# A change to a kernel

A Trainium2 kernel in Tile. Each change is traced through the code before it is run; then its result is given, and at the end why.

## The inputs

From the reference program:

~~~python
D_MODEL = 1024
BATCH = 1
SEQ = 1024
DEPTH = 1
N_MEM = 256
EPS = 1e-6
MIX_WIDTH = D_MODEL
ATTN_WIDTH = MIX_WIDTH // 2
ATTN_HEAD_DIM = 64
ATTN_Q_HEADS = ATTN_WIDTH // ATTN_HEAD_DIM
ATTN_KV_HEADS = ATTN_Q_HEADS // 4
ATTN_KV_WIDTH = ATTN_KV_HEADS * ATTN_HEAD_DIM
WINDOW = 128
BLOCK = 128
HGRN_WIDTH = MIX_WIDTH - ATTN_WIDTH
HGRN_VAL_DIM = 128
HGRN_HEADS = HGRN_WIDTH // HGRN_VAL_DIM
HGRN_KEY_DIM = 128
HGRN_FDIM = HGRN_HEADS * HGRN_KEY_DIM
CHUNK = 64
IN_SPLITS = (ATTN_WIDTH, ATTN_KV_WIDTH, ATTN_KV_WIDTH, HGRN_FDIM, HGRN_FDIM, HGRN_WIDTH, HGRN_WIDTH)
IN_PROJ_WIDTH = sum(IN_SPLITS)
CA_HEADS = 4
CA_HEAD_DIM = D_MODEL // CA_HEADS
CA_WIDTH = CA_HEADS * CA_HEAD_DIM
D_FF = 2816
CONV_WIDTH = 3
kernel_name = "hybrid_swa_sink_hgrn2_memxattn_convffn"
_first_inputs = setup_inputs
_narrow_inputs = setup_inputs
~~~

The reference program's inputs, by name, type and shape:

~~~text
x: float32 [1, 1024, 1024]
mem: float32 [1, 256, 1024]
mix_pre_norm: float32 [1, 1024]
w_in: float32 [1, 1024, 2816]
attn_sinks: float32 [1, 8]
hgrn_lb_logits: float32 [2, 512]
hgrn_out_norm: float32 [1, 128]
w_out: float32 [1, 1024, 1024]
mix_post_norm: float32 [1, 1024]
ca_pre_norm: float32 [1, 1024]
mem_norm: float32 [1, 1024]
ca_wq: float32 [1, 1024, 1024]
ca_wk: float32 [1, 1024, 1024]
ca_wv: float32 [1, 1024, 1024]
ca_wo: float32 [1, 1024, 1024]
ca_post_norm: float32 [1, 1024]
ffn_pre_norm: float32 [1, 1024]
ffn_w_up: float32 [1, 1024, 5632]
ffn_conv_w: float32 [1, 3, 5632]
ffn_conv_b: float32 [1, 5632]
ffn_w_down: float32 [1, 2816, 1024]
ffn_post_norm: float32 [1, 1024]
~~~

## The kernel

This version passes the check below.

~~~python
from contextlib import ExitStack
import numpy as np
import concourse.bass as bass
import concourse.tile as tile
from concourse import mybir
from concourse._compat import with_exitstack
F32 = mybir.dt.float32
F32R = mybir.dt.float32r
U8 = mybir.dt.uint8
AF = mybir.ActivationFunctionType
ALU = mybir.AluOpType
AX = mybir.AxisListType
PSUM = bass.MemoryType.PSUM
DRAM = bass.MemoryType.DRAM
P = 128
T = 1024
D = 1024
NM = 256
NB = T // P
KD = D // P
DFF = 2816
NF = DFF // P
EPS = 1e-6
NEG = -1e30
LEVELS = (1, 2, 4, 8, 16)
C_QA, C_KA, C_VA, C_QH, C_FH, C_IH, C_GH = 0, 512, 640, 768, 1280, 1792, 2304
@with_exitstack
def tile_layer(ctx: ExitStack, tc: tile.TileContext, a: dict, out: bass.AP):
    nc = tc.nc
    pe, act, dve, pool, sp = nc.tensor, nc.scalar, nc.vector, nc.gpsimd, nc.sync
    cpool = ctx.enter_context(tc.tile_pool(name="cpool", bufs=1))
    up = ctx.enter_context(tc.tile_pool(name="up", bufs=43))
    hs = ctx.enter_context(tc.tile_pool(name="hs", bufs=3))
    hh = ctx.enter_context(tc.tile_pool(name="hh", bufs=3))
    st = ctx.enter_context(tc.tile_pool(name="st", bufs=4))
    pj_pool = ctx.enter_context(tc.tile_pool(name="pj", bufs=2, space=PSUM))
    sm_pool = ctx.enter_context(tc.tile_pool(name="sm", bufs=4, space=PSUM))
    dram = ctx.enter_context(tc.tile_pool(name="dram", bufs=1, space=DRAM))
    count = [0]
    def nm(s):
        count[0] += 1
        return f"{s}_{count[0]}"
    def U(s, shape=(P, 1024), dt=F32):
        return up.tile(list(shape), dt, tag="u", name=nm(s))
    def HS(s, shape=(P, 1024), dt=F32):
        return hs.tile(list(shape), dt, tag="hs", name=nm(s))
    def HH(s, shape=(P, 1024), dt=F32):
        return hh.tile(list(shape), dt, tag="hh", name=nm(s))
    def ST(s, n):
        return st.tile([P, n], F32, tag=f"{s}{n}", name=nm(s))
    def PJ(s, shape=(P, 1024)):
        return pj_pool.tile(list(shape), F32, tag="pj", name=nm(s))
    def SM(s, shape=(P, 512)):
        return sm_pool.tile(list(shape), F32, tag="sm", name=nm(s))
    def split(src, hi, lo, eng=dve):
        act.copy(hi, src)
        eng.tensor_tensor(lo, src, hi.bitcast(F32), op=ALU.subtract)
    def split_u(src, s, shape=(P, 1024), eng=dve):
        hi, lo = U(s + "h", shape, F32R), U(s + "l", shape, F32R)
        split(src, hi, lo, eng)
        return hi, lo
    def rstd(ss, n=1, eps=EPS):
        r = ST("rstd", n)
        pool.tensor_scalar(r, ss, eps, None, op0=ALU.add)
        pool.tensor_tensor(r, r, mhalf[:, :n], op=ALU.pow)
        return r
    def mean_sq(src, junk):
        ss = ST("ss", 1)
        act.activation(junk, src, AF.Square, scale=1.0 / 32, accum_out=ss)
        return ss
    def bcast_row(v, s, alloc):
        t = alloc(s)
        sp.dma_start(t, v.rearrange("(a n) -> a n", a=1).to_broadcast([P, D]))
        return t
    late = tc.keep_in_program_order
    ident = cpool.tile([P, P], F32, name="ident")
    dve.memset(ident, 0.0)
    pool.affine_select(out=ident, in_=ident, compare_op=ALU.not_equal, fill=1.0,
                       base=0, pattern=[[-1, P]], channel_multiplier=1)
    mhalf = cpool.tile([P, 8], F32, name="mhalf")
    dve.memset(mhalf, -0.5)
    def load_x(tb, alloc):
        t = alloc("x")
        sp.dma_start(t, a["x"][tb * P:(tb + 1) * P, :])
        return t
    def tok_norm(xt, wrow, h):
        r = rstd(mean_sq(xt, h if h is not xt else U("sq")))
        dve.scalar_tensor_tensor(h, xt, r[:, 0:1], wrow, op0=ALU.mult, op1=ALU.mult)
        return h
    def new_half(s):
        return [(U(s + "h", (P, 2, 512), F32R), U(s + "l", (P, 2, 512), F32R)) for _ in range(4)]
    def turn_block(h, dst, b):
        for g in range(2):
            ps = SM("tp", (P, 4, P))
            for i in range(4):
                ft = g * 4 + i
                pe.transpose(ps[:, i, :], h[:, ft * P:(ft + 1) * P], ident)
            for i in range(2):
                hi, lo = dst[2 * g + i]
                c = slice(b * P, (b + 1) * P)
                split(ps[:, 2 * i:2 * i + 2, :], hi[:, :, c], lo[:, :, c])
    w_in, w_out, w_up, w_dn = a["w_in"], a["w_out"], a["ffn_w_up"], a["ffn_w_down"]
    def cols(w, *cs):
        return ("cols", [(w, c, n) for c, n in cs])
    def rows(w, *rs):
        return ("rows", [(w, r, n) for r, n in rs])
    order = [cols(w_in, (C_KA, P)), ("wide", [(w_in, C_VA, P), (w_in, C_IH, P)])]
    for j in range(4):
        order.append(cols(w_in, (C_QA + 64 * j, 64), (C_QA + 256 + 64 * j, 64)))
        if j == 1:
            order.append(("wide", [(w_in, C_IH + P, 2 * P)]))
        if j == 3:
            order.append(cols(w_in, (C_IH + 3 * P, P)))
        order += [cols(w_in, (c + P * j, P)) for c in (C_GH, C_QH, C_FH)]
    order += [cols(a["ca_wk"], (P * i, P)) for i in range(KD)]
    for k in range(KD):
        order.append(cols(a["ca_wv"], (P * k, P)))
        order.append(rows(w_out, (64 * k, 64), (256 + 64 * k, 64)) if k < 4 else rows(w_out, (P * k, P)))
    for h in range(4):
        order += [("wq", (q, h)) for q in range(2)]
    order += [rows(a["ca_wo"], (P * k, P)) for k in range(KD)]
    ups = [[cols(w_up, (P * j, P)), cols(w_up, (DFF + P * j, P))] for j in range(NF)]
    order += ups[0] + ups[1]
    groups = [(g, g + 1) for g in range(0, NF - 4, 2)] + [tuple(range(NF - 4, NF))]
    for i, g in enumerate(groups):
        for j in groups[i + 1] if i + 1 < len(groups) else ():
            order += ups[j]
        order += [rows(w_dn, (P * j, P)) for j in g]
    loaded, ready, taken = [], [], [0]
    def load_next():
        kind, arg = order[len(loaded)]
        if kind == "rows":
            t, o = (HS if arg[0][0] is a["ca_wo"] else U)("w"), 0
            for w, r, n in arg:
                sp.dma_start(t[o:o + n], w[r:r + n, :])
                o += n
        elif kind == "cols":
            t, o = U("w", (P, KD, P)), 0
            for w, c, n in arg:
                sp.dma_start(t[:, :, o:o + n], w[:, c:c + n].rearrange("(k p) n -> p k n", p=P))
                o += n
        elif kind == "wide":
            t = [U("w", (P, 4, 256)) for _ in range(2)]
            for i in range(2):
                o = 0
                for w, c, n in arg:
                    sp.dma_start(t[i][:, :, o:o + n], w[512 * i:512 * i + 512, c:c + n]
                                 .rearrange("(k p) n -> p k n", p=P))
                    o += n
        else:
            q, h = arg
            t = U("w", (P, 4, NM))
            sp.dma_start(t, a["ca_wq"][q * 512:(q + 1) * 512, h * NM:(h + 1) * NM]
                         .rearrange("(k p) n -> p k n", p=P))
        loaded.append(t)
    def ahead(la, sa):
        while len(loaded) < min(taken[0] + la, len(order)):
            load_next()
        while len(ready) < min(taken[0] + sa, len(order)):
            n = len(ready)
            t, (kind, arg) = loaded[n], order[n]
            loaded[n] = None
            if kind == "wide":
                t = [split_u(t[i], "w", (P, 4, 256)) for i in range(2)]
            elif kind != "wq":
                t = split_u(t, "w", (P, KD, P) if kind == "cols" else (P, 1024),
                            pool if arg[0][0] is a["ca_wo"] else dve)
            ready.append(t)
    def weight(la=3, sa=1):
        taken[0] += 1
        ahead(la, 0)
        ahead(0, sa)
        r = ready[taken[0] - 1]
        ready[taken[0] - 1] = None
        return r
    def feat_part(ps, wp, hts, t0, n):
        whi, wlo = wp
        half, c = t0 // 512, t0 % 512
        m = 0
        for k in range(KD):
            hhi, hlo = hts[half][k // 2]
            for l, r in ((whi, hhi), (whi, hlo), (wlo, hhi)):
                pe.matmul(ps[:, t0:t0 + n], l[:, k, :], r[:, k % 2, c:c + n],
                          start=(m == 0), stop=(m == 23))
                m += 1
    def feat(ps, wp, hts):
        whi, wlo = wp
        for k in range(KD):
            for j, (l, sel) in enumerate(((whi, 0), (whi, 1), (wlo, 0))):
                for half in range(2):
                    pe.matmul(ps[:, half * 512:(half + 1) * 512], l[:, k, :],
                              hts[half][k // 2][sel][:, k % 2, :],
                              start=(k == 0 and j == 0), stop=(k == KD - 1 and j == 2))
    def to_tokens(src, s):
        dst = U(s, (P, NB, P))
        ps = PJ("tt", (P, NB, P))
        for b in range(NB):
            pe.transpose(ps[:, b, :], src[:, b * P:(b + 1) * P], ident)
        act.copy(dst, ps)
        return dst
    def wide_block(ps, wp, hts, tb):
        half, c = tb // 4, (tb % 4) * P
        m = 0
        for k in range(KD):
            hhi, hlo = hts[half][k // 2]
            whi, wlo = wp[k // 4]
            for l, r in ((hhi, whi), (hhi, wlo), (hlo, whi)):
                pe.matmul(ps[:, tb % 4, :], l[:, k % 2, c:c + P], r[:, k % 4, :],
                          start=(m == 0), stop=(m == 23))
                m += 1
    hT = [new_half("hT"), new_half("hT")]
    xs = [load_x(0, U)]
    wrow = bcast_row(a["mix_pre_norm"], "wmix", U)
    xs += [load_x(1, U)]
    load_next()
    xs += [load_x(tb, U) for tb in range(2, 4)]
    load_next()
    xs += [load_x(tb, U) for tb in range(4, 8)]
    ps_k = PJ("pk")
    va, vh0 = U("va", (P, NB, P)), U("vh", (P, NB, P))
    for tb in range(2):
        tok_norm(xs[tb], wrow, xs[tb])
    for q in range(4):
        for tb in (2 * q, 2 * q + 1):
            turn_block(xs[tb], hT[tb // 4], tb % 4)
        if q == 0:
            first = [weight(2, 0), weight(3, 0)]
        if q < 3:
            for tb in (2 * q + 2, 2 * q + 3):
                tok_norm(xs[tb], wrow, xs[tb])
        else:
            ahead(3, 1)
        feat_part(ps_k, first[0], hT, q * 256, 256)
        if q % 2 == 0:
            ps_v = PJ("pv", (P, 4, 256))
        for tb in (2 * q, 2 * q + 1):
            wide_block(ps_v, first[1], hT, tb)
        if q % 2 == 1:
            act.copy(va[:, 2 * q - 2:2 * q + 2, :], ps_v[:, :, :P])
            act.copy(vh0[:, 2 * q - 2:2 * q + 2, :], ps_v[:, :, P:])
    pv1 = HH("pv1", (P, 2, P))
    par = cpool.tile([P, 192], F32, name="par")
    late(sp.dma_start(pv1[0:1, 0, :], a["hgrn_out_norm"].rearrange("(r n) -> r n", n=P)))
    late(sp.dma_start(pv1[1:9, 0, :], a["hgrn_lb_logits"].rearrange("l (r n) -> (l r) n", n=P)))
    late(sp.dma_start(pv1[9:53, 0, :], a["ffn_conv_b"].rearrange("(r n) -> r n", n=P)))
    late(sp.dma_start(pv1[53:97, 0, :], a["ffn_conv_w"][0].rearrange("(r n) -> r n", n=P)))
    late(sp.dma_start(pv1[0:44, 1, :], a["ffn_conv_w"][1].rearrange("(r n) -> r n", n=P)))
    late(sp.dma_start(pv1[44:88, 1, :], a["ffn_conv_w"][2].rearrange("(r n) -> r n", n=P)))
    pst = SM("pst")
    pe.transpose(pst[:, 0:97], pv1[:97, 0, :], ident[:97, :97])
    pe.transpose(pst[:, 97:185], pv1[:88, 1, :], ident[:88, :88])
    late(dve.tensor_copy(par[:, :185], pst[:, :185]))
    onw = cpool.tile([P, 1], F32, name="onw")
    dve.tensor_scalar(onw, par[:, 0:1], float(P ** 0.5), None, op0=ALU.mult)
    def conv_b(j):
        return par[:, 9 + j:10 + j]
    def conv_w(i, j):
        c = 53 + 44 * i + j
        return par[:, c:c + 1]
    lbm = cpool.tile([P, 4], F32, name="lbm")
    lb = cpool.tile([P, 4], F32, name="lb")
    omlb = cpool.tile([P, 4], F32, name="omlb")
    ksc = cpool.tile([P, 4], F32, name="ksc")
    e0 = cpool.tile([P, 8], F32, name="e0")
    dve.tensor_tensor(lbm, par[:, 1:5], par[:, 5:9], op=ALU.max)
    dve.tensor_tensor(e0[:, 0:4], par[:, 1:5], lbm, op=ALU.subtract)
    dve.tensor_tensor(e0[:, 4:8], par[:, 5:9], lbm, op=ALU.subtract)
    act.activation(e0, e0, AF.Exp)
    dve.tensor_tensor(lbm, e0[:, 0:4], e0[:, 4:8], op=ALU.add)
    dve.reciprocal(lbm, lbm)
    dve.tensor_tensor(lb, e0[:, 0:4], lbm, op=ALU.mult)
    dve.tensor_tensor(omlb, e0[:, 4:8], lbm, op=ALU.mult)
    dve.tensor_scalar(ksc, omlb, float(P ** -0.5), None, op0=ALU.mult)
    sink = cpool.tile([P, 8], F32, name="sink")
    late(sp.dma_start(sink, a["attn_sinks"].rearrange("(a n) -> a n", a=1).to_broadcast([P, 8])))
    swam = cpool.tile([P, 2 * P], F32, name="swam")
    late(sp.dma_start(swam, a["swa_mask"]))
    lvm = cpool.tile([P, 6, 32], U8, name="lvm")
    lvf = HS("lvf", (P, 6, 32))
    late(sp.dma_start(lvf, a["lev_mask"]))
    late(dve.tensor_copy(lvm, lvf))
    AT = cpool.tile([P, NB, P], F32, name="AT")
    late(pool.memset(AT, 0.0))
    Ad = cpool.tile([P, NB, 32], F32, name="Ad")
    late(pool.memset(Ad, 0.0))
    kah, kal = split_u(ps_k, "ka")
    mT = [None] * 8
    def swa(j, qh, ql):
        for g in range(2):
            s = [HS("s", (P, 2, 2, 2 * P)) for _ in range(2)]
            mx = ST("mx", 8)
            for i in range(2):
                pss = [SM("s", (P, 2, 2 * P)) for _ in range(2)]
                first = g == 0 and i == 0
                for b in range(2):
                    n = g * 4 + 2 * i + b
                    lo = P if n == 0 else 0
                    for m, (l, k) in enumerate(((qh, kah), (qh, kal), (ql, kah))):
                        for h in range(2):
                            r = slice(64 * h, 64 * h + 64)
                            pe.matmul(pss[h][:, b, lo:], l[r, n * P:(n + 1) * P],
                                      k[r, (n - 1) * P + lo:(n + 1) * P],
                                      start=(m == 0), stop=(m == 2))
                if first:
                    pool.memset(s[i][:, 0, :, :P], NEG)
                for h in range(2):
                    if first:
                        parts = ((0, 1, P), (1, 2, 0))
                    else:
                        parts = ((0, 2, 0),)
                    for b0, b1, lo in parts:
                        dve.scalar_tensor_tensor(
                            s[i][:, b0:b1, h, lo:], pss[h][:, b0:b1, lo:], 0.125,
                            swam[:, lo:].rearrange("p (a k) -> p a k", a=1)
                            .to_broadcast([P, b1 - b0, 2 * P - lo]),
                            op0=ALU.mult, op1=ALU.add)
            for i in range(2):
                dve.tensor_reduce(mx[:, 4 * i:4 * i + 4], s[i], axis=AX.X, op=ALU.max)
            sk = sink[:, j:j + 5:4].rearrange("p (a k) -> p a k", a=1).to_broadcast([P, 4, 2])
            mx3 = mx.rearrange("p (a k) -> p a k", k=2)
            dve.tensor_tensor(mx3, mx3, sk, op=ALU.max)
            nmx = ST("nmx", 8)
            dve.tensor_scalar(nmx, mx, -1.0, None, op0=ALU.mult)
            es = ST("es", 8)
            dve.tensor_tensor(es.rearrange("p (a k) -> p a k", k=2), sk,
                              mx3, op=ALU.subtract)
            act.activation(es, es, AF.Exp)
            sm = ST("sum", 8)
            for b in range(4):
                for h in range(2):
                    c = 2 * b + h
                    t = s[b // 2][:, b % 2, h]
                    act.activation(t, t, AF.Exp, bias=nmx[:, c:c + 1], accum_out=sm[:, c:c + 1])
            dve.tensor_tensor(sm, sm, es, op=ALU.add)
            ri = ST("ri", 8)
            dve.reciprocal(ri, sm)
            for b in range(4):
                t = s[b // 2][:, b % 2]
                dve.tensor_tensor(t, t, ri[:, 2 * b:2 * b + 2].rearrange("p (a k) -> p a k", k=1)
                                   .to_broadcast([P, 2, 2 * P]), op=ALU.mult)
            po = SM("po", (P, 4, P))
            for b in range(4):
                n = g * 4 + b
                kbs = (1,) if n == 0 else (0, 1)
                pt = SM("pt", (P, 2, 2, P))
                ptt = HS("ptt", (P, 2, 2, P))
                for h in range(2):
                    for kb in kbs:
                        pe.transpose(pt[:, h, kb, :], s[b // 2][:, b % 2, h, kb * P:(kb + 1) * P], ident)
                act.copy(ptt[:, :, kbs[0]:, :], pt[:, :, kbs[0]:, :])
                for h in range(2):
                    r = slice(64 * h, 64 * h + 64)
                    for kb in kbs:
                        pe.matmul(po[r, b, :], va[:, n - 1 + kb, r], ptt[:, h, kb, :],
                                  start=(kb == kbs[0]), stop=(kb == 1))
            act.copy(mT[j][:, g * 512:(g + 1) * 512], po)
    def hgrn(j, f, qP, kS, v):
        Tt = HH("Tt")
        def v3(t, h):
            return t.rearrange("p (n w h) -> p n w h", w=2, h=h)
        for li, h in enumerate((0,) + LEVELS):
            ps = SM("lv", (P, NB, 32))
            for c in range(NB):
                for b in range(4):
                    o = c * P + b * 32
                    pe.matmul(ps[b * 32:(b + 1) * 32, c, :], kS[:, o:o + 32], qP[:, o:o + 32],
                              start=True, stop=True, tile_position=(0, b * 32))
            dve.copy_predicated(Ad, lvm[:, li:li + 1, :].to_broadcast([P, NB, 32]), ps)
            if h == 0:
                dve.tensor_tensor(qP, qP, f, op=ALU.mult)
                tot, off = f, 0
                continue
            tot, off = merge(qP, kS, tot, Tt, off, h)
        for b in range(4):
            pool.tensor_copy(AT[b * 32:(b + 1) * 32, :, b * 32:(b + 1) * 32],
                             Ad[b * 32:(b + 1) * 32])
        ps = SM("lv", (P, NB, 32))
        for c in range(NB):
            for b in (0, 2):
                o = c * P + b * 32
                pe.matmul(ps[b * 32:(b + 1) * 32, c, :], kS[:, o:o + 32], qP[:, o + 32:o + 64],
                          start=True, stop=True, tile_position=(0, b * 32))
        for b in (0, 2):
            act.copy(AT[b * 32:(b + 1) * 32, :, b * 32 + 32:b * 32 + 64], ps[b * 32:(b + 1) * 32])
        tot, off = merge(qP, kS, tot, Tt, off, 32)
        ps = SM("lv", (P, NB, 64))
        for c in range(NB):
            o = c * P
            pe.matmul(ps[:64, c, :], kS[:, o:o + 64], qP[:, o + 64:o + P], start=True, stop=True)
        act.copy(AT[:64, :, 64:], ps[:64])
        tot, off = merge(qP, kS, tot, Tt, off, 64)
        S = HH("S", (P, NB, P))
        kT = HH("kT", (P, NB, P))
        for g in range(2):
            ps = SM("kt", (P, 4, P))
            for b in range(4):
                c = g * 4 + b
                if c < NB - 1:
                    pe.transpose(ps[:, b, :], kS[:, c * P:(c + 1) * P], ident)
            e = 4 if g == 0 else 3
            act.copy(kT[:, g * 4:g * 4 + e, :], ps[:, :e])
        for g in range(2):
            ps = SM("ds", (P, 4, P))
            for b in range(4):
                c = g * 4 + b
                if c == NB - 1:
                    break
                pe.matmul(ps[:, b, :], kT[:, c, :], v[:, c, :], start=True, stop=True)
                if c == 0:
                    dve.tensor_copy(S[:, 1, :], ps[:, b, :])
                else:
                    dve.scalar_tensor_tensor(S[:, c + 1, :], S[:, c, :], Tt[:, off + c:off + c + 1],
                                             ps[:, b, :], op0=ALU.mult, op1=ALU.add)
        ons = []
        for g in range(2):
            po = SM("o", (P, 4, P))
            ss = ST("oss", 4)
            for b in range(4):
                c = g * 4 + b
                pe.matmul(po[:, b, :], AT[:, c, :], v[:, c, :], start=True, stop=(c == 0))
                if c > 0:
                    pe.matmul(po[:, b, :], qP[:, c * P:(c + 1) * P], S[:, c, :], start=False, stop=True)
            on = HH("on", (P, 4, P))
            for b in range(4):
                act.activation(on[:, b, :], po[:, b, :], AF.Square, accum_out=ss[:, b:b + 1])
            r = rstd(ss, 4, EPS * P)
            dve.tensor_tensor(on, po, r.rearrange("p (a k) -> p a k", k=1).to_broadcast([P, 4, P]),
                              op=ALU.mult)
            ons.append(on)
        return ons
    def hgrn_end(j, ons):
        for g in range(2):
            pt = SM("ot", (P, 4, P))
            for b in range(4):
                pe.transpose(pt[:, b, :], ons[g][:, b, :], ident)
            m = mT[4 + j][:, g * 512:(g + 1) * 512]
            dve.scalar_tensor_tensor(m, pt.rearrange("p a k -> p (a k)"), onw[:, 0:1], m,
                                     op0=ALU.mult, op1=ALU.mult)
    def merge(qP, kS, tot, Tt, off, h):
        n = T // h
        src = tot[:, off:off + n] if tot is Tt else tot
        t2 = src.rearrange("p (n w) -> p n w", w=2)
        q4 = qP.rearrange("p (n w h) -> p n w h", w=2, h=h)
        k4 = kS.rearrange("p (n w h) -> p n w h", w=2, h=h)
        bc = [P, n // 2, h]
        dve.tensor_tensor(k4[:, :, 0, :], k4[:, :, 0, :], t2[:, :, 1:2].to_broadcast(bc), op=ALU.mult)
        dve.tensor_tensor(q4[:, :, 1, :], q4[:, :, 1, :], t2[:, :, 0:1].to_broadcast(bc), op=ALU.mult)
        noff = off + n if tot is Tt else 0
        dve.tensor_tensor(Tt[:, noff:noff + n // 2], t2[:, :, 0], t2[:, :, 1], op=ALU.mult)
        return Tt, noff
    ms = []
    def mem_load():
        for i in range(2):
            t = U("mem")
            sp.dma_start(t, a["mem"][i * P:(i + 1) * P, :])
            ms.append(t)
        wrow = bcast_row(a["mem_norm"], "wmem", U)
        for t in ms:
            tok_norm(t, wrow, t)
    def mem_norm():
        mem = []
        for q in range(2):
            hi, lo = U("memh", (P, 4, NM), F32R), U("meml", (P, 4, NM), F32R)
            for i in range(2):
                ps = PJ("tm", (P, 2, NM))
                for i2 in range(2):
                    ft = q * 4 + i * 2 + i2
                    for b in range(2):
                        pe.transpose(ps[:, i2, b * P:(b + 1) * P], ms[b][:, ft * P:(ft + 1) * P], ident)
                split(ps, hi[:, 2 * i:2 * i + 2, :], lo[:, 2 * i:2 * i + 2, :])
            mem.append((hi, lo))
        return mem
    vh = [vh0, None, None, None]
    for j in range(4):
        w = weight()
        ps = PJ("pqa")
        feat(ps, w, hT)
        mT[j] = U("mTa")
        act.copy(mT[j], ps)
        swa(j, *split_u(mT[j], "qa"))
        if j:
            hgrn_end(j - 1, ons)
        if j == 1:
            w = weight()
            vh[1:3] = [U("vh", (P, NB, P)) for _ in range(2)]
            for half in range(2):
                ps = PJ("pv", (P, 4, 256))
                for b in range(4):
                    wide_block(ps, w, hT, half * 4 + b)
                for i in range(2):
                    act.copy(vh[1 + i][:, half * 4:half * 4 + 4, :], ps[:, :, i * P:(i + 1) * P])
        if j == 3:
            w = weight()
            ps = PJ("pi")
            feat(ps, w, hT)
            vtmp = U("vtmp")
            act.copy(vtmp, ps)
            vh[3] = to_tokens(vtmp, "vh")
        v, vh[j] = vh[j], None
        w = weight()
        ps = PJ("pg")
        feat(ps, w, hT)
        mT[4 + j] = U("mTh")
        act.activation(mT[4 + j], ps, AF.Silu)
        w = weight()
        ps = PJ("pq")
        feat(ps, w, hT)
        qP = U("qP")
        act.activation(qP, ps, AF.Silu)
        w = weight()
        if j == 3:
            mem_load()
        ps = PJ("pf")
        feat(ps, w, hT)
        f = U("f")
        kS = U("kS")
        act.activation(f, ps, AF.Sigmoid)
        act.activation(kS, ps, AF.Sigmoid, scale=-1.0)
        dve.tensor_scalar(f, f, omlb[:, j:j + 1], lb[:, j:j + 1], op0=ALU.mult, op1=ALU.add)
        dve.tensor_scalar(kS, kS, ksc[:, j:j + 1], None, op0=ALU.mult)
        if j == 3:
            mem = mem_norm()
        ons = hgrn(j, f, qP, kS, v)
    def mem_proj(s):
        res = [U(s, (P, 4, NM)) for _ in range(2)]
        for dp in range(4):
            ps = PJ("pm", (P, 2, NM))
            for i in range(2):
                whi, wlo = weight(4, 2)
                if s == "cvT":
                    wo.append(weight(4, 2))
                n = 0
                for k in range(KD):
                    mh, ml = mem[k // 4]
                    for l, r in ((whi, mh), (whi, ml), (wlo, mh)):
                        pe.matmul(ps[:, i, :], l[:, k, :], r[:, k % 4, :],
                                  start=(n == 0), stop=(n == 23))
                        n += 1
            act.copy(res[dp // 2][:, (dp % 2) * 2:(dp % 2) * 2 + 2, :], ps)
        return res
    wo = []
    ckT = mem_proj("ckT")
    hgrn_end(3, ons)
    cvT = mem_proj("cvT")
    def tok_mm(ps, lhs, rhs):
        lhi, llo = lhs
        for k in range(KD):
            rhi, rlo = rhs[k]
            for j, (l, r) in enumerate(((lhi, rhi), (lhi, rlo), (llo, rhi))):
                for ch in range(2):
                    pe.matmul(ps[:, ch * 512:(ch + 1) * 512], l[:, k, :], r[:, ch * 512:(ch + 1) * 512],
                              start=(k == 0 and j == 0), stop=(k == KD - 1 and j == 2))
    def post(src, wrow, xt, alloc):
        y = alloc("y")
        r = rstd(mean_sq(src, y))
        dve.scalar_tensor_tensor(y, src, r[:, 0:1], wrow, op0=ALU.mult, op1=ALU.mult)
        dve.tensor_tensor(y, y, xt, op=ALU.add)
        return y
    w_post = bcast_row(a["mix_post_norm"], "wpost", U)
    w_pre = bcast_row(a["ca_pre_norm"], "wpre", U)
    x1d = dram.tile([NB, P, D], F32, name="x1d")
    hT2 = []
    def out_split(tb):
        mh, ml = U("mh", (P, KD, P), F32R), U("ml", (P, KD, P), F32R)
        for k in range(KD):
            split(mT[k][:, tb * P:(tb + 1) * P], mh[:, k, :], ml[:, k, :])
        return mh, ml
    def out_mm(m):
        ps = PJ("po")
        tok_mm(ps, m, wo)
        return ps
    def out_post(tb, ps):
        xt = load_x(tb, HH)
        x1 = post(ps, w_post, xt, HS)
        sp.dma_start(x1d[tb], x1)
        h = HH("h")
        tok_norm(x1, w_pre, h)
        t = U("hT2", (P, KD, P))
        for g in range(2):
            pt = SM("th", (P, 4, P))
            for b in range(4):
                ft = g * 4 + b
                pe.transpose(pt[:, b, :], h[:, ft * P:(ft + 1) * P], ident)
            act.copy(t[:, g * 4:g * 4 + 4, :], pt)
        hT2.append(t)
    WK = [[None, None] for cp in range(4)]
    def wq_turn(h):
        wst = [weight(3, 0) for _ in range(2)]
        kp = split_u(ckT[h // 2][:, (h % 2) * 2:(h % 2) * 2 + 2, :], "ck", (P, 2, NM))
        wT = []
        for d in range(2):
            hi, lo = U("wqTh", (P, D), F32R), U("wqTl", (P, D), F32R)
            for q in range(2):
                pt = SM("tq")
                for c in range(4):
                    pe.transpose(pt[:, c * P:(c + 1) * P], wst[q][:, c, d * P:(d + 1) * P], ident)
                split(pt, hi[:, q * 512:(q + 1) * 512], lo[:, q * 512:(q + 1) * 512])
            wT.append((hi, lo))
        return kp, wT
    def wk_mm(h, kp, wT):
        kh, kl = kp
        for cp in range(4):
            ps = SM("wk", (P, 2, NM))
            for i in range(2):
                ct = cp * 2 + i
                n = 0
                for d in range(2):
                    for l, r in ((wT[d][0], kh), (wT[d][0], kl), (wT[d][1], kh)):
                        pe.matmul(ps[:, i, :], l[:, ct * P:(ct + 1) * P], r[:, d, :],
                                  start=(n == 0), stop=(n == 5))
                        n += 1
            if h % 2 == 0:
                WK[cp][h // 2] = [U("WK", (P, 2, 512), F32R) for _ in range(2)]
            hi, lo = WK[cp][h // 2]
            c0 = (h % 2) * NM
            split(ps, hi[:, :, c0:c0 + NM], lo[:, :, c0:c0 + NM])
    pend, m = None, out_split(0)
    for tb in range(NB):
        ps = out_mm(m)
        if tb + 1 < NB:
            m = out_split(tb + 1)
        if pend is not None:
            out_post(*pend)
        if tb == NB - 2:
            cur = wq_turn(0)
        pend = (tb, ps)
    wk_mm(0, *cur)
    cur = wq_turn(1)
    out_post(*pend)
    for h in range(1, 4):
        wk_mm(h, *cur)
        if h < 3:
            cur = wq_turn(h + 1)
    PT = []
    def score_split(tb):
        return split_u(hT2[tb], "h2", (P, KD, P))
    def score_mm(hp2):
        hi2, lo2 = hp2
        ps = PJ("sc", (P, 4, NM))
        for k in range(KD):
            for j, (l, sel) in enumerate(((hi2, 0), (hi2, 1), (lo2, 0))):
                for hp in range(2):
                    pe.matmul(ps[:, 2 * hp:2 * hp + 2, :], l[:, k, :], WK[k // 2][hp][sel][:, k % 2, :],
                              start=(k == 0 and j == 0), stop=(k == KD - 1 and j == 2))
        return ps
    def score_post(ps):
        mx = ST("cmx", 4)
        dve.tensor_reduce(mx, ps, axis=AX.X, op=ALU.max)
        dve.tensor_scalar(mx, mx, -1.0 / 16, None, op0=ALU.mult)
        sm = ST("csum", 4)
        p = HH("p", (P, 4, NM))
        for h in range(4):
            act.activation(p[:, h, :], ps[:, h, :], AF.Exp, scale=1.0 / 16, bias=mx[:, h:h + 1],
                           accum_out=sm[:, h:h + 1])
        ri = ST("cri", 4)
        dve.reciprocal(ri, sm)
        for h in range(4):
            pool.tensor_scalar(p[:, h, :], p[:, h, :], ri[:, h:h + 1], None, op0=ALU.mult)
        pth, ptl = U("pth", (P, KD, P), F32R), U("ptl", (P, KD, P), F32R)
        p2 = p.rearrange("p h m -> p (h m)")
        for g in range(2):
            pt = SM("tp", (P, 4, P))
            for b in range(4):
                m = g * 4 + b
                pe.transpose(pt[:, b, :], p2[:, m * P:(m + 1) * P], ident)
            split(pt, pth[:, g * 4:g * 4 + 4, :], ptl[:, g * 4:g * 4 + 4, :])
        PT.append((pth, ptl))
    pend, m = None, score_split(0)
    for tb in range(NB):
        ps = score_mm(m)
        if tb + 1 < NB:
            m = score_split(tb + 1)
        if pend is not None:
            score_post(pend)
        if tb == NB - 2:
            ahead(3, 2)
        pend = ps
    VW = []
    def vw_prep(h):
        vp = split_u(cvT[h // 2][:, (h % 2) * 2:(h % 2) * 2 + 2, :], "cv", (P, 2, NM))
        return vp, [weight(3, 2) for _ in range(2)]
    cur = vw_prep(0)
    for h in range(4):
        (vh, vl), wr = cur
        if h < 3:
            cur = vw_prep(h + 1)
        for mt in range(2):
            ps = PJ("vw")
            for d in range(2):
                for j, (l, r) in enumerate(((vh, wr[d][0]), (vh, wr[d][1]), (vl, wr[d][0]))):
                    for ch in range(2):
                        pe.matmul(ps[:, ch * 512:(ch + 1) * 512], l[:, d, mt * P:(mt + 1) * P],
                                  r[:, ch * 512:(ch + 1) * 512],
                                  start=(d == 0 and j == 0), stop=(d == 1 and j == 2))
            VW.append(split_u(ps, "VW"))
        if h == 0:
            score_post(pend)
    w_post = bcast_row(a["ca_post_norm"], "wpost", U)
    w_pre = bcast_row(a["ffn_pre_norm"], "wpre", U)
    x2d = dram.tile([NB, P, D], F32, name="x2d")
    hT = []
    def att_mm(tb):
        ps = PJ("co")
        tok_mm(ps, PT[tb], VW)
        PT[tb] = None
        return ps
    def att_post(tb, ps):
        xt = HH("x1")
        sp.dma_start(xt, x1d[tb])
        x2 = post(ps, w_post, xt, HS)
        sp.dma_start(x2d[tb], x2)
        h = HH("h")
        tok_norm(x2, w_pre, h)
        if tb % 4 == 0:
            hT.append(new_half("hT3"))
        turn_block(h, hT[tb // 4], tb % 4)
    pend = None
    for tb in range(NB):
        ps = att_mm(tb)
        if pend is not None:
            att_post(*pend)
        pend = (tb, ps)
    att_post(*pend)
    yacc = [None] * NB
    def conv(ps, j):
        c = (HS if j < NF else HH)("c")
        act.activation(c, ps, AF.Identity, scale=conv_w(2, j), bias=conv_b(j))
        dve.scalar_tensor_tensor(c[:, 1:], ps[:, :T - 1], conv_w(1, j), c[:, 1:],
                                 op0=ALU.mult, op1=ALU.add)
        dve.scalar_tensor_tensor(c[:, 2:], ps[:, :T - 2], conv_w(0, j), c[:, 2:],
                                 op0=ALU.mult, op1=ALU.add)
        return c
    def up_tile(j):
        wg = weight()
        pg = PJ("ug")
        if j == 0:
            wv, pv = weight(), PJ("uv")
            for half in range(2):
                feat_part(pg, wg, hT, half * 512, 512)
                feat_part(pv, wv, hT, half * 512, 512)
        else:
            feat(pg, wg, hT)
        g = conv(pg, j)
        act.activation(g, g, AF.Gelu_apprx_tanh)
        if j:
            wv, pv = weight(sa=2), PJ("uv")
            feat(pv, wv, hT)
        v = conv(pv, NF + j)
        dve.tensor_tensor(g, g, v, op=ALU.mult)
        return split_u(g, "g")
    def down(js, gs):
        ws = [weight() for j in js]
        for tb in range(NB):
            if yacc[tb] is None:
                yacc[tb] = U("yacc")
            for ch in range(2):
                ps = SM("dn")
                n = 0
                for (ghi, glo), (whi, wlo) in zip(gs, ws):
                    for l, r in ((ghi, whi), (ghi, wlo), (glo, whi)):
                        pe.matmul(ps, l[:, tb * P:(tb + 1) * P], r[:, ch * 512:(ch + 1) * 512],
                                  start=(n == 0), stop=(n == 3 * len(js) - 1))
                        n += 1
                y = yacc[tb][:, ch * 512:(ch + 1) * 512]
                if js[0] == 0:
                    act.copy(y, ps)
                else:
                    dve.tensor_tensor(y, ps, y, op=ALU.add)
            if js[-1] == NF - 1:
                xt = HH("x2")
                sp.dma_start(xt, x2d[tb])
                y = HS("y")
                ss = ST("ss", 2)
                for ch in range(2):
                    c = slice(ch * 512, (ch + 1) * 512)
                    act.activation(y[:, c], yacc[tb][:, c], AF.Square, scale=1.0 / 32,
                                   accum_out=ss[:, ch:ch + 1])
                s1 = ST("ss", 1)
                pool.tensor_tensor(s1, ss[:, 0:1], ss[:, 1:2], op=ALU.add)
                r = rstd(s1)
                for ch in range(2):
                    c = slice(ch * 512, (ch + 1) * 512)
                    dve.scalar_tensor_tensor(y[:, c], yacc[tb][:, c], r[:, 0:1], w_fpost[:, c],
                                             op0=ALU.mult, op1=ALU.mult)
                    (dve if tb == NB - 1 else pool).tensor_tensor(y[:, c], y[:, c], xt[:, c], op=ALU.add)
                    sp.dma_start(out[tb * P:(tb + 1) * P, c], y[:, c])
    w_fpost = bcast_row(a["ffn_post_norm"], "wfp", U)
    pend = None
    for js in groups:
        gs = [up_tile(j) for j in js]
        if pend is not None:
            down(*pend)
        pend = (js, gs)
    down(*pend)
_INS = ['x', 'mem', 'mix_pre_norm', 'w_in', 'attn_sinks', 'hgrn_lb_logits', 'hgrn_out_norm',
        'w_out', 'mix_post_norm', 'ca_pre_norm', 'mem_norm', 'ca_wq', 'ca_wk', 'ca_wv', 'ca_wo',
        'ca_post_norm', 'ffn_pre_norm', 'ffn_w_up', 'ffn_conv_w', 'ffn_conv_b', 'ffn_w_down',
        'ffn_post_norm']
def _constants():
    q = np.arange(P)[:, None]
    k = np.arange(2 * P)[None, :]
    d = q + P - k
    swa = np.where((d >= 0) & (d < P), 0.0, NEG).astype(np.float32)
    s = (np.arange(P) % 32)[:, None, None]
    t = np.arange(32)[None, None, :]
    lev = [s == t] + [(s // h + 1 == t // h) & (t // h % 2 == 1) for h in LEVELS]
    lev = np.concatenate(lev, axis=1).astype(np.float32)
    return {"swa_mask": swa, "lev_mask": np.ascontiguousarray(lev)}
def kernel(**inputs):
    import concourse.bacc as _bacc
    from concourse.bass_utils import run_bass_kernel_spmd as _run
    nc = _bacc.Bacc("TRN2", target_bir_lowering=False, num_devices=1)
    arrays, args = {}, {}
    data = {}
    for name in _INS:
        v = np.asarray(inputs[name])
        data[name] = v if name == 'hgrn_lb_logits' else v[0]
    data.update(_constants())
    for name, v in data.items():
        v = np.ascontiguousarray(v)
        arrays[f"in_{name}"] = v
        args[name] = nc.dram_tensor(f"in_{name}", v.shape, mybir.dt.from_np(v.dtype),
                                    kind="ExternalInput").ap()
    out = nc.dram_tensor("out_0", (T, D), F32, kind="ExternalOutput").ap()
    with tile.TileContext(nc) as tc:
        tile_layer(tc, args, out)
    r = _run(nc, [arrays], core_ids=[0])
    return r.results[0]["out_0"].reshape(1, T, D)
~~~

## The check

Each version is built for the chip and then run in the instruction-level simulator with its race detector on. The run must end, and the outputs must be finite and agree with the reference within bounds. A version can fail by a data race, a semaphore race, a deadlock, NaN or inf, wrong values, a read of memory that it has not written, or a refusal by the build. The simulator fills memory that was never written with NaN and refuses most reads of bytes that still belong to an earlier tile. Tile gives a tile its slot at its first write; tiles of one tag take their slots in the order in which the code first writes them, while other ready work may be reordered; a deadlock over slots is found when the kernel is built. The race detector takes semaphore waits and drains, with what follows from them, as order. Queue order serves between TensorE's matmuls and transposes, except in the row-tile case below; on another engine it does not order a compute instruction's write after an earlier compute instruction's read, whatever the distance. It also counts as data races, when nothing orders them, two engines on one PSUM bank and 32-partition quadrant, reads included; two matmuls from different row tiles of one tiling mode into one bank and quadrant; and two Pool instructions in which different Q7 cores both read or both write the same 16 partitions, the cores being counted from each operand's start partition. A wait on an engine's compute instruction covers its earlier compute instructions. Most reads of SBUF or PSUM bytes last written under another tensor's name are refused, padding included.

## Change 1, to the kernel above

~~~diff
--- before.py
+++ after.py
@@ -116,8 +116,7 @@
     for k in range(KD):
         order.append(cols(a["ca_wv"], (P * k, P)))
         order.append(rows(w_out, (64 * k, 64), (256 + 64 * k, 64)) if k < 4 else rows(w_out, (P * k, P)))
-    for h in range(4):
-        order += [("wq", (q, h)) for q in range(2)]
+    order += [cols(a["ca_wq"], (P * i, P)) for i in range(KD)]
     order += [rows(a["ca_wo"], (P * k, P)) for k in range(KD)]
     ups = [[cols(w_up, (P * j, P)), cols(w_up, (DFF + P * j, P))] for j in range(NF)]
     order += ups[0] + ups[1]
@@ -147,11 +146,6 @@
                     sp.dma_start(t[i][:, :, o:o + n], w[512 * i:512 * i + 512, c:c + n]
                                  .rearrange("(k p) n -> p k n", p=P))
                     o += n
-        else:
-            q, h = arg
-            t = U("w", (P, 4, NM))
-            sp.dma_start(t, a["ca_wq"][q * 512:(q + 1) * 512, h * NM:(h + 1) * NM]
-                         .rearrange("(k p) n -> p k n", p=P))
         loaded.append(t)
     def ahead(la, sa):
         while len(loaded) < min(taken[0] + la, len(order)):
@@ -162,7 +156,7 @@
             loaded[n] = None
             if kind == "wide":
                 t = [split_u(t[i], "w", (P, 4, 256)) for i in range(2)]
-            elif kind != "wq":
+            else:
                 t = split_u(t, "w", (P, KD, P) if kind == "cols" else (P, 1024),
                             pool if arg[0][0] is a["ca_wo"] else dve)
             ready.append(t)
@@ -292,12 +286,12 @@
             for i in range(2):
                 pss = [SM("s", (P, 2, 2 * P)) for _ in range(2)]
                 first = g == 0 and i == 0
-                for b in range(2):
-                    n = g * 4 + 2 * i + b
-                    lo = P if n == 0 else 0
-                    for m, (l, k) in enumerate(((qh, kah), (qh, kal), (ql, kah))):
-                        for h in range(2):
-                            r = slice(64 * h, 64 * h + 64)
+                for h in range(2):
+                    r = slice(64 * h, 64 * h + 64)
+                    for b in range(2):
+                        n = g * 4 + 2 * i + b
+                        lo = P if n == 0 else 0
+                        for m, (l, k) in enumerate(((qh, kah), (qh, kal), (ql, kah))):
                             pe.matmul(pss[h][:, b, lo:], l[r, n * P:(n + 1) * P],
                                       k[r, (n - 1) * P + lo:(n + 1) * P],
                                       start=(m == 0), stop=(m == 2))
@@ -543,12 +537,12 @@
     hgrn_end(3, ons)
     cvT = mem_proj("cvT")
     def tok_mm(ps, lhs, rhs):
-        lhi, llo = lhs
         for k in range(KD):
+            lhi, llo = lhs[k]
             rhi, rlo = rhs[k]
             for j, (l, r) in enumerate(((lhi, rhi), (lhi, rlo), (llo, rhi))):
                 for ch in range(2):
-                    pe.matmul(ps[:, ch * 512:(ch + 1) * 512], l[:, k, :], r[:, ch * 512:(ch + 1) * 512],
+                    pe.matmul(ps[:, ch * 512:(ch + 1) * 512], l, r[:, ch * 512:(ch + 1) * 512],
                               start=(k == 0 and j == 0), stop=(k == KD - 1 and j == 2))
     def post(src, wrow, xt, alloc):
         y = alloc("y")
@@ -556,15 +550,15 @@
         dve.scalar_tensor_tensor(y, src, r[:, 0:1], wrow, op0=ALU.mult, op1=ALU.mult)
         dve.tensor_tensor(y, y, xt, op=ALU.add)
         return y
-    w_post = bcast_row(a["mix_post_norm"], "wpost", U)
-    w_pre = bcast_row(a["ca_pre_norm"], "wpre", U)
+    w_post = bcast_row(a["mix_post_norm"], "wpost", HS)
+    w_pre = bcast_row(a["ca_pre_norm"], "wpre", HH)
     x1d = dram.tile([NB, P, D], F32, name="x1d")
-    hT2 = []
+    hT = []
     def out_split(tb):
         mh, ml = U("mh", (P, KD, P), F32R), U("ml", (P, KD, P), F32R)
         for k in range(KD):
             split(mT[k][:, tb * P:(tb + 1) * P], mh[:, k, :], ml[:, k, :])
-        return mh, ml
+        return [(mh[:, k, :], ml[:, k, :]) for k in range(KD)]
     def out_mm(m):
         ps = PJ("po")
         tok_mm(ps, m, wo)
@@ -573,113 +567,81 @@
         xt = load_x(tb, HH)
         x1 = post(ps, w_post, xt, HS)
         sp.dma_start(x1d[tb], x1)
-        h = HH("h")
-        tok_norm(x1, w_pre, h)
-        t = U("hT2", (P, KD, P))
-        for g in range(2):
-            pt = SM("th", (P, 4, P))
-            for b in range(4):
-                ft = g * 4 + b
-                pe.transpose(pt[:, b, :], h[:, ft * P:(ft + 1) * P], ident)
-            act.copy(t[:, g * 4:g * 4 + 4, :], pt)
-        hT2.append(t)
-    WK = [[None, None] for cp in range(4)]
-    def wq_turn(h):
-        wst = [weight(3, 0) for _ in range(2)]
-        kp = split_u(ckT[h // 2][:, (h % 2) * 2:(h % 2) * 2 + 2, :], "ck", (P, 2, NM))
-        wT = []
-        for d in range(2):
-            hi, lo = U("wqTh", (P, D), F32R), U("wqTl", (P, D), F32R)
-            for q in range(2):
-                pt = SM("tq")
-                for c in range(4):
-                    pe.transpose(pt[:, c * P:(c + 1) * P], wst[q][:, c, d * P:(d + 1) * P], ident)
-                split(pt, hi[:, q * 512:(q + 1) * 512], lo[:, q * 512:(q + 1) * 512])
-            wT.append((hi, lo))
-        return kp, wT
-    def wk_mm(h, kp, wT):
-        kh, kl = kp
-        for cp in range(4):
-            ps = SM("wk", (P, 2, NM))
-            for i in range(2):
-                ct = cp * 2 + i
-                n = 0
-                for d in range(2):
-                    for l, r in ((wT[d][0], kh), (wT[d][0], kl), (wT[d][1], kh)):
-                        pe.matmul(ps[:, i, :], l[:, ct * P:(ct + 1) * P], r[:, d, :],
-                                  start=(n == 0), stop=(n == 5))
-                        n += 1
-            if h % 2 == 0:
-                WK[cp][h // 2] = [U("WK", (P, 2, 512), F32R) for _ in range(2)]
-            hi, lo = WK[cp][h // 2]
-            c0 = (h % 2) * NM
-            split(ps, hi[:, :, c0:c0 + NM], lo[:, :, c0:c0 + NM])
-    pend, m = None, out_split(0)
+        tok_norm(x1, w_pre, xt)
+        if tb % 4 == 0:
+            hT.append(new_half("hT2"))
+        turn_block(xt, hT[tb // 4], tb % 4)
+    pend, ms = None, [out_split(0), out_split(1)]
     for tb in range(NB):
-        ps = out_mm(m)
-        if tb + 1 < NB:
-            m = out_split(tb + 1)
+        ps = out_mm(ms.pop(0))
+        if tb + 2 < NB:
+            ms.append(out_split(tb + 2))
         if pend is not None:
             out_post(*pend)
-        if tb == NB - 2:
-            cur = wq_turn(0)
         pend = (tb, ps)
-    wk_mm(0, *cur)
-    cur = wq_turn(1)
-    out_post(*pend)
-    for h in range(1, 4):
-        wk_mm(h, *cur)
-        if h < 3:
-            cur = wq_turn(h + 1)
-    PT = []
-    def score_split(tb):
-        return split_u(hT2[tb], "h2", (P, KD, P))
-    def score_mm(hp2):
-        hi2, lo2 = hp2
-        ps = PJ("sc", (P, 4, NM))
-        for k in range(KD):
-            for j, (l, sel) in enumerate(((hi2, 0), (hi2, 1), (lo2, 0))):
-                for hp in range(2):
-                    pe.matmul(ps[:, 2 * hp:2 * hp + 2, :], l[:, k, :], WK[k // 2][hp][sel][:, k % 2, :],
-                              start=(k == 0 and j == 0), stop=(k == KD - 1 and j == 2))
-        return ps
-    def score_post(ps):
-        mx = ST("cmx", 4)
-        dve.tensor_reduce(mx, ps, axis=AX.X, op=ALU.max)
-        dve.tensor_scalar(mx, mx, -1.0 / 16, None, op0=ALU.mult)
-        sm = ST("csum", 4)
-        p = HH("p", (P, 4, NM))
-        for h in range(4):
-            act.activation(p[:, h, :], ps[:, h, :], AF.Exp, scale=1.0 / 16, bias=mx[:, h:h + 1],
-                           accum_out=sm[:, h:h + 1])
-        ri = ST("cri", 4)
-        dve.reciprocal(ri, sm)
-        for h in range(4):
-            pool.tensor_scalar(p[:, h, :], p[:, h, :], ri[:, h:h + 1], None, op0=ALU.mult)
-        pth, ptl = U("pth", (P, KD, P), F32R), U("ptl", (P, KD, P), F32R)
-        p2 = p.rearrange("p h m -> p (h m)")
-        for g in range(2):
-            pt = SM("tp", (P, 4, P))
-            for b in range(4):
-                m = g * 4 + b
-                pe.transpose(pt[:, b, :], p2[:, m * P:(m + 1) * P], ident)
-            split(pt, pth[:, g * 4:g * 4 + 4, :], ptl[:, g * 4:g * 4 + 4, :])
-        PT.append((pth, ptl))
-    pend, m = None, score_split(0)
-    for tb in range(NB):
-        ps = score_mm(m)
-        if tb + 1 < NB:
-            m = score_split(tb + 1)
-        if pend is not None:
-            score_post(pend)
-        if tb == NB - 2:
-            ahead(3, 2)
-        pend = ps
     VW = []
     def vw_prep(h):
         vp = split_u(cvT[h // 2][:, (h % 2) * 2:(h % 2) * 2 + 2, :], "cv", (P, 2, NM))
         return vp, [weight(3, 2) for _ in range(2)]
-    cur = vw_prep(0)
+    PT = [None] * KD
+    qT = [None] * KD
+    def query(i):
+        w, ps = weight(), PJ("cq")
+        feat(ps, w, hT)
+        qT[i] = split_u(ps, "cq")
+    w2 = [weight(3, 2), weight(3, 1)]
+    ps2 = [PJ("cq"), PJ("cq")]
+    for half in range(2):
+        for i in range(2):
+            feat_part(ps2[i], w2[i], hT, half * 512, 512)
+        if half == 0:
+            out_post(*pend)
+    for i in range(2):
+        qT[i] = split_u(ps2[i], "cq")
+    def scores(h):
+        kh, kl = split_u(ckT[h // 2][:, (h % 2) * 2:(h % 2) * 2 + 2, :], "ck", (P, 2, NM))
+        p = [HH("p", (P, 4, NM)) for _ in range(2)]
+        for t2 in range(4):
+            ps = SM("sc", (P, 2, NM))
+            for i in range(2):
+                c = slice((2 * t2 + i) * P, (2 * t2 + i + 1) * P)
+                m = 0
+                for d in range(2):
+                    qh, ql = qT[2 * h + d]
+                    for l, r in ((qh, kh), (qh, kl), (ql, kh)):
+                        pe.matmul(ps[:, i, :], l[:, c], r[:, d, :], start=(m == 0), stop=(m == 5))
+                        m += 1
+            mx = ST("cmx", 2)
+            dve.tensor_reduce(mx, ps, axis=AX.X, op=ALU.max)
+            dve.tensor_scalar(mx, mx, -1.0 / 16, None, op0=ALU.mult)
+            sm = ST("csum", 2)
+            pt = p[t2 // 2][:, (t2 % 2) * 2:(t2 % 2) * 2 + 2, :]
+            for i in range(2):
+                act.activation(pt[:, i, :], ps[:, i, :], AF.Exp, scale=1.0 / 16, bias=mx[:, i:i + 1],
+                               accum_out=sm[:, i:i + 1])
+            ri = ST("cri", 2)
+            dve.reciprocal(ri, sm)
+            dve.tensor_tensor(pt, pt, ri.rearrange("p (a k) -> p a k", k=1).to_broadcast([P, 2, NM]),
+                              op=ALU.mult)
+        qT[2 * h] = qT[2 * h + 1] = None
+        return p
+    def probs(h, p):
+        for mt in range(2):
+            hi, lo = U("pth", dt=F32R), U("ptl", dt=F32R)
+            for half in range(2):
+                ps = SM("tp")
+                for b in range(4):
+                    pe.transpose(ps[:, b * P:(b + 1) * P], p[half][:, b, mt * P:(mt + 1) * P], ident)
+                c = slice(half * 512, (half + 1) * 512)
+                split(ps, hi[:, c], lo[:, c])
+            PT[2 * h + mt] = (hi, lo)
+    for h in range(3):
+        query(2 * h + 2)
+        p = scores(h)
+        query(2 * h + 3)
+        if h == 2:
+            cur = vw_prep(0)
+        probs(h, p)
     for h in range(4):
         (vh, vl), wr = cur
         if h < 3:
@@ -694,15 +656,17 @@
                                   start=(d == 0 and j == 0), stop=(d == 1 and j == 2))
             VW.append(split_u(ps, "VW"))
         if h == 0:
-            score_post(pend)
+            p = scores(3)
+        if h == 2:
+            probs(3, p)
     w_post = bcast_row(a["ca_post_norm"], "wpost", U)
     w_pre = bcast_row(a["ffn_pre_norm"], "wpre", U)
     x2d = dram.tile([NB, P, D], F32, name="x2d")
     hT = []
     def att_mm(tb):
         ps = PJ("co")
-        tok_mm(ps, PT[tb], VW)
-        PT[tb] = None
+        c = slice(tb * P, (tb + 1) * P)
+        tok_mm(ps, [(hi[:, c], lo[:, c]) for hi, lo in PT], VW)
         return ps
     def att_post(tb, ps):
         xt = HH("x1")
~~~

### Trace

1. The diff, in order.
 - `order`: eight `cols(a["ca_wq"], ...)` entries replace eight raw `("wq", ...)` entries. They take tag "u" slots.
 - `load_next`, `ahead`: the "wq" branch goes, so every ca_wq weight is now split into two F32R tiles.
 - `swa`: the loop nest becomes h, b, m; banks `pss[0]`, `pss[1]` (tag "sm").
 - `tok_mm`: takes a list of (hi, lo) slices.
 - `w_post`, `w_pre` move from tag "u" to "hs" and "hh".
 - `out_split`/`out_post`: two splits are kept ahead in `ms`; the output goes to `new_half("hT2")`, eight "u" tiles per four blocks.
 - The WK fold is removed; `query`, `scores`, `probs` are added with "pj", "sm", "hh" and "u" tiles, and `att_mm` slices `PT`.

2. `swa` order. Does `start=(m == 0)` for b=1 harm b=0 in one bank? Per bank the order stays b=0 m=0,1,2, then b=1 m=0,1,2. The first group has finished when the second clears the bits, and clearing leaves data alone, as the Trainium skill's PSUM page states. Row tile h=0 writes only `pss[0]` and h=1 only `pss[1]`, so two row tiles never meet in one bank here. Closed by `pss[h][:, b, lo:]`.

3. Names. `ms` is rebound to splits, and `mem_load`/`mem_norm` read `ms`. Both run at j == 3, before the rebinding. `hT` is rebound to `[]` after the last projection from the old `hT`; `feat` receives it as an argument. Nothing stale is read.

4. "hs" and "hh" in the out loop (3 slots each). `w_post` holds one "hs" slot, leaving two for `y`; `w_pre` holds one "hh" slot, leaving two for `xt`. `tok_norm(x1, w_pre, xt)` overwrites `xt` after `post` has added it. The ca_wo weights also load into "hs". The first is loaded at `query(5)` (three ahead of wq5), after `out_post(7)` has last read `w_post`. These two tags suffice.

5. "pj" (2 slots). `pend` holds the PSUM tile of block 7 while `ps2[0]` and `ps2[1]` are both written at half 0, before `out_post(*pend)` in code. That is three live tiles. Is it a cycle? The reads of block 7's tile are `mean_sq(src, y)` on ScalarE and the first `scalar_tensor_tensor` on VectorE. They need `out_mm(7)`, `w_post` and an "hs" slot, not `ps2[1]`. Ready work may move ahead, so the slot can free; no cycle arises from this tag alone.

6. Tag "u" has `bufs=43`. The live set at the start of the out loop must be counted. The last weight call in `mem_proj("cvT")` is `wo.append(weight(4, 2))` for w_out row block 7. `loaded` reaches `taken + 4`, so wq0 to wq3 are loaded; `ready` reaches `taken + 2`, so wq0 and wq1 are split. Live with later uses:
 - `mT`: 8 (read by every `out_split`, the last being split 7).
 - `wo`: 8 pairs = 16 (read by every `out_mm`).
 - `ckT` 2, `cvT` 2 (read by `scores` and `vw_prep`).
 - wq0, wq1 pairs = 4; raw wq2, wq3 = 2.

 The sum is 34. In the passing code the wq part is 4 raw tiles, with `w_post` and `w_pre` adding 2: also 34. The move of those two rows exactly pays for the two extra split tiles.

7. Just before that, at the same call: `mem` 4, `mT` 8, `ckT` and `cvT` 4, `wo` 16, the wv7 pair 2, wq0 pair 2, wq1 raw plus its pair 3, wq2 and wq3 raw 2. That is 41 of 43, so the projection itself fits.

8. Out loop, first trips. `ms` starts with splits 0 and 1: 34 + 4 = 38. tb=0: `out_mm(0)` frees split 0, and split 2 takes its two slots: 38. tb=1: `out_mm(1)` frees split 1, split 3 comes in: 38. Then `out_post(0)` runs `hT.append(new_half("hT2"))`, and `turn_block` for block 0 first-writes all eight tiles (g = 0, 1; i = 0, 1; hi and lo). 38 + 8 = 46, over 43.

9. Does reordering rescue this? Five of the eight tiles get slots. `out_mm(2)` needs no hT tile, only split 2 and the "pj" slot freed by `out_post(0)`'s reads. It can go early and free 2 slots: seven of eight. `out_mm(3)` needs split 3 and the slot of ps1, whose readers in `out_post(1)` are ready with the third "hs" slot. It can go too, freeing 2 more. The eighth tile is written, and 34 + 8 = 42 slots are held. So the excess at step 8 alone is survivable.

10. Next in code order on tag "u" is `out_split(4)`, from tb=2: `mh` and `ml`. One slot is free. `mh` takes the 43rd at `act.copy(hi, src)`; `ml` needs a 44th. Which holder can release?
 - `mT`: splits 4 to 7 still read all eight tiles, and `ml` of split 4 is blocked.
 - `wo`: `out_mm(4)` to `out_mm(7)` read it, and `out_mm(4)` reads `ml` already at k=0.
 - hT2's first eight: read by `feat_part` and `feat`, whose block groups complete only after later blocks.
 - wq0, wq1: read by `feat_part(ps2[i], w2[i], hT, ...)` in both halves, the second needing hT[1].
 - raw wq2, wq3: released only by their split, whose two new "u" tiles stand behind split 4 in the order.
 - `ckT`, `cvT`: their splits also allocate later "u" tiles.

 No holder can release without `ml`. The wait closes on itself.

11. Check of the tile size and tag: `U` gives every one of these `tag="u"`, each of 4 KiB per partition, one slot apiece; `(P, 2, 512)` and `(P, KD, P)` are full slots. `hT` from the first phase (16 tiles), `va`, `vh`, `f`, `qP`, `kS` and `mem` have had their last reads, so they do not even enter the 42. In the passing code the loop adds one "u" tile per block (`hT2`) and peaks near 41 before `mT` is released, so the limit held there.

12. Remaining places. At tb=5 the second `new_half` would bring 26 + 16 + 4 = 46 with `mT` gone; after `out_mm(6)` and `out_mm(7)` it would fall to 42, so that place is passable alone. `scores`: `p` takes two of three "hh" slots and `probs` releases them before the next `scores`. In its softmax the scale 1/16 and bias `-mx/16` agree, and `ri` is broadcast over [P, 2, 256], matching `pt`. `PT[2 * h + mt]` lines up with `VW`, appended in the order h, mt. No wrong value is seen.

13. Weighing. The one fault found is the "u" shortage: 42 tiles held plus two for split 4 against 43 slots, which reordering cannot cure because first writes of one tag keep code order. It does not depend on timing and is met while the kernel is built. The expected result is a slot deadlock during scheduling, before any simulation.

Verdict before the run: it deadlocks (chance of passing: 5 in 100).

### Result

The version deadlocked.

~~~text
DeadlockException: Deadlock detected!
Tile ml_593_4984 (needed by I-4986, InstTensorTensor from kernel.py::57) is waiting for a slot of tag 'u' of pool 'up' (bufs=43); all of that tag's slots are held by ckT_474_4146, ckT_475_4147, cvT_509_4416, cvT_510_4417, hT2h_581_4908, hT2h_583_4910, hT2h_585_4912, hT2h_587_4914, hT2l_582_4909, hT2l_584_4911, hT2l_586_4913, hT2l_588_4915, mTa_183_1524, mTa_278_2514, mTa_366_3298, mTa_94_746, mTh_141_1017, mTh_239_2013, mTh_327_2797, mTh_422_3648, mh_592_4983, w_557_4679, w_560_4685, wh_505_4375, wh_516_4428, wh_522_4465, wh_529_4503, wh_535_4539, wh_542_4577, wh_548_4613, wh_555_4651, wh_558_ [cut]
Tile x_653_5483 (needed by I-5484, InstDMACopy from kernel.py::84) is waiting for a slot of tag 'hh' of pool 'hh' (bufs=3); all of that tag's slots are held by wpre_564_4718, x_627_5307, x_644_5399.
If the tiles on a line above must be live at the same time, raise bufs= for their tag or give some of them another tag.
  line 789, in kernel: with tile.TileContext(nc) as tc:
~~~

## Trying a fix

Step 10 found it: ml_593_4984 is split 4's lo, mh_592_4983 holding the 43rd slot of tag 'u'. Prefetch must shrink from six tiles to three. After PT16, VW16, w_post/w_pre 2 and five prefetched, hT3's eight likewise exceed 43; one prefetched tile fits.

~~~diff
--- before.py
+++ after.py
@@ -521,7 +521,7 @@
             ps = PJ("pm", (P, 2, NM))
             for i in range(2):
-                whi, wlo = weight(4, 2)
+                whi, wlo = weight(2, 1)
                 if s == "cvT":
-                    wo.append(weight(4, 2))
+                    wo.append(weight(2, 1))
                 n = 0
                 for k in range(KD):
@@ -583,5 +583,5 @@
     def vw_prep(h):
         vp = split_u(cvT[h // 2][:, (h % 2) * 2:(h % 2) * 2 + 2, :], "cv", (P, 2, NM))
-        return vp, [weight(3, 2) for _ in range(2)]
+        return vp, [weight(1, 0) for _ in range(2)]
     PT = [None] * KD
     qT = [None] * KD
~~~

The out loop starts with 31 tiles; two splits and eight hT2 tiles make exactly 43, and mT's release pays for the second eight. The attention loop holds 35 plus eight, again 43; its second eight wait for att_mm(6) and att_mm(7), which need no 'u' slot and can move ahead. Both fits leave no spare slot, so one miscounted holder would deadlock again. The patch changes prefetch counts only, so values should stand. Chance of passing: 83 in 100.

The patched version passed the check.

The run confirms that the shortage of 'u' slots is gone; the patched version was not run on a chip. "must shrink from six tiles to three" is false: five would leave 33 + 8 + 2 = 43. So in the out loop "one miscounted holder would deadlock again" is also false. The patch cures the fault, but cuts the prefetch in both memory projections to one weight split and a second loaded, and in `vw_prep` to one weight loaded and none split. No run tested the `vw_prep` hunk alone, so its need is unproven. In the attention loop a sum above 43 does not by itself mean a deadlock: `att_mm(2)` to `att_mm(7)` need no 'u' slot either, and once they are done `PT` and `VW` are released. The try's warning about one miscounted holder is therefore unsupported there too.

## Why change 1 failed

First writes of one tag keep code order, a rule that the check's text gives. Ready work may pass a blocked write, but it frees a slot only if it needs nothing behind that write. At split 4 no such work is left. The earlier kernel was protected because its out loop added one `hT2` tile per block, not eight at once.

On a chip. The build stops while the instructions are being ordered, so no program exists and nothing reaches a chip.

The trace in hindsight. The verdict was right, by the true cause. Step 10 decided it, and the counts of steps 6 to 9 hold.

The result supports step 9: no `mh` or `ml` of splits 2 and 3 is among the holders shown, and the 43 close without them, so `out_mm(2)` and `out_mm(3)` were ordered early. Steps 4, 5 and 12 speak in part of code behind the stop, which the failing build did not reach. Step 12's second `new_half` also stands in the patched version, with a smaller base. Its figure of 42 after `out_mm(6)` and `out_mm(7)` is false: `out_mm(7)` is also the last reader of the 16 `wo` tiles, so 26 would be left. Its conclusion that the place is passable is not harmed. The trace did not count tag "u" in the attention loop, where `PT` is no longer released block by block. The patched version lowers that count too, so the runs do not tell whether the loop would have stopped the build.

To carry over. When a loop replaces one long-lived tile per block by a whole group written at once, count the tag's slots at the group's own first writes and at the first writes that follow it, including weights loaded and split ahead. Release only what can finish without that write before comparing with `bufs`.
